# A change to a kernel

A Trainium2 kernel in Tile. Each change is traced through the code before it is run; then its result is given, and at the end why.

## The inputs

From the reference program:

~~~python
D_MODEL = 2048
BATCH = 1
SEQ = 256
DEPTH = 1
D_MIX = D_MODEL
GMLP_WIDTH = D_MIX // 2
GMLP_GROUP = 128
GMLP_HEADS = GMLP_WIDTH // GMLP_GROUP
CHUNK = 128
V_HEAD = 128
MLA_WIDTH = D_MIX - GMLP_WIDTH
MLA_HEADS = MLA_WIDTH // V_HEAD
QK_NOPE = 128
QK_ROPE = 64
Q_RANK = D_MODEL // 4
KV_RANK = D_MODEL // 8
IN_COLS = 2 * GMLP_WIDTH + Q_RANK + KV_RANK + QK_ROPE
D_FF = ((8 * D_MODEL // 3 + 255) // 256) * 256
Q_BLOCK = 128
ROPE_THETA = 10000.0
EPS = 1e-6
N_MOD = 9
kernel_name = "hybrid_gmlp_mla_macaron_adaln_encoder"
_first_inputs = setup_inputs
_narrow_inputs = setup_inputs
~~~

The reference program's inputs, by name, type and shape:

~~~text
x: float32 [1, 256, 2048]
c: float32 [1, 2048]
positions: int32 [1, 256]
w_ada: float32 [1, 2048, 18432]
b_ada: float32 [1, 18432]
ffn1_norm: float32 [1, 2048]
ffn1_w_gate: float32 [1, 2048, 5632]
ffn1_w_up: float32 [1, 2048, 5632]
ffn1_w_down: float32 [1, 5632, 2048]
mix_norm: float32 [1, 2048]
w_in: float32 [1, 2048, 2880]
gmlp_v_norm: float32 [1, 1024]
gmlp_w_s: float32 [1, 8, 128, 128]
gmlp_b_s: float32 [1, 8, 128]
q_lat_norm: float32 [1, 512]
w_uq: float32 [1, 512, 1536]
kv_lat_norm: float32 [1, 256]
w_ukv: float32 [1, 256, 2048]
q_nope_norm: float32 [1, 128]
q_rope_norm: float32 [1, 64]
k_nope_norm: float32 [1, 128]
k_rope_norm: float32 [1, 64]
out_norm_gmlp: float32 [1, 1024]
out_norm_mla: float32 [1, 1024]
w_out: float32 [1, 2048, 2048]
ffn2_norm: float32 [1, 2048]
ffn2_w_gate: float32 [1, 2048, 5632]
ffn2_w_up: float32 [1, 2048, 5632]
ffn2_w_down: float32 [1, 5632, 2048]
final_norm: float32 [1, 2048]
~~~

## The kernel

This version passes the check below. Parts that the changes do not touch are left out, as marked.

~~~python
import math
from contextlib import ExitStack
import concourse.bass as bass
import concourse.tile as tile
from concourse import mybir
from concourse._compat import with_exitstack
F32 = mybir.dt.float32
F32R = mybir.dt.float32r
I32 = mybir.dt.int32
AF = mybir.ActivationFunctionType
ALU = mybir.AluOpType
AX = mybir.AxisListType
PSUM = bass.MemoryType.PSUM
P = 128
D = 2048
T = 256
KT = D // P
FF = 5632
NPG = 22
HALF_PG = 11
FK = 22
GROUPS = (3, 3, 3, 3, 4)
PASSES = ((0, 1), (2,), (3,))
EARLY = 4 * len(PASSES[0])
ADA_UP1 = (0, 2, 4, 4, 1, 1, 4, 2, 2, 2, 4)
ADA_DOWN1 = (1, 1, 1, 1, 2, 1, 0, 0, 1, 2, 2, 0, 1, 0, 1, 1)
ADA_MIX = {
    "ckv": (2, 1, 0, 1), "v0": (0, 1, 0, 1), "v1": (1, 0, 0, 0),
# ... lines 29 to 31 left out
HEADS = 8
EPS = 1e-6
SCALE = (128 + 64) ** -0.5
SH1, SC1, G1, SH2, SC2, G2, SH3, SC3, G3 = range(9)
COLS = {}
_at = 0
# ... lines 38 to 46 left out
NCST = _at
NCST1 = COLS["mix_norm"][0]
def _parts(value, bits, n):
    out = []
    for _ in range(n - 1):
        e = math.floor(math.log2(value))
        q = 2.0 ** (e - bits + 1)
        part = math.floor(value / q) * q
        out.append(part)
        value -= part
    out.append(value)
    return out
TWO_PI_PARTS = _parts(2.0 * math.pi, 11, 4)
@with_exitstack
def encoder_layer(ctx: ExitStack, tc: tile.TileContext, xT, pos, cst, vnorm, w_ada, gu1k, gu1, dn1,
                  win_a, win_b, wuq, wukv, w_sT, wout, gu2, dn2, outT, *gu1g):
    nc = tc.nc
    dve, act, pe, pool, sync = nc.vector, nc.scalar, nc.tensor, nc.gpsimd, nc.sync
    const = ctx.enter_context(tc.tile_pool(name="const", bufs=1))
    rawp = ctx.enter_context(tc.tile_pool(name="rawp", bufs=5))
    splitp = ctx.enter_context(tc.tile_pool(name="splitp", bufs=4))
    nslot = ctx.enter_context(tc.tile_pool(name="nslot", bufs=1))
    tmp = ctx.enter_context(tc.tile_pool(name="tmp", bufs=2))
    psum = ctx.enter_context(tc.tile_pool(name="psum", bufs=4, space=PSUM))
    h = const.tile([P, KT, T], F32, name="h")
    cs1 = const.tile([P, NCST1], F32, name="cs1")
    cs2 = const.tile([P, NCST - NCST1], F32, name="cs2")
    cb = const.tile([P, D], F32, name="cb")
    mods = const.tile([P, 9, KT], F32, name="mods")
    stats = const.tile([P, 192], F32, name="stats")
    ones_d = const.tile([P, 1], F32, name="ones_d")
    ones_w = const.tile([P, 1], F32, name="ones_w")
    half_m = const.tile([P, 16], F32, name="half_m")
    cosn = const.tile([P, 2, 32], F32, name="cosn")
    sinn = const.tile([P, 2, 32], F32, name="sinn")
    def col(name, a=0, b=None):
        s, n = COLS[name]
        cs, s = (cs1, s) if s < NCST1 else (cs2, s - NCST1)
        return cs[:, s + a : s + (n if b is None else b)]
    ident = col("ident")
# ... lines 87 to 93 left out
    mark = {"stat": 0, "dve": None, "act": None}
    def stat(n):
        at = mark["stat"]
        mark["stat"] = at + n
        return stats[:, at : at + n]
    def bank(tag, name):
        return psum.tile([P, 512], F32, tag=tag, name=name)
    def mm(out, w, x, start, stop):
        return pe.matmul(out, w, x, start=start, stop=stop, skip_group_check=True)
    def mod_col(m, d, pieces=1, pinned=False):
        w = rawp.tile([P, D], F32, tag="raw", name=f"ada{m}_{d}")
        sync.dma_start(w, w_ada[m, d])
        def product():
            acc = mods[:, m, d : d + 1]
            for i in range(pieces):
                sl = slice(i * D // pieces, (i + 1) * D // pieces)
                dve.tensor_tensor_reduce(out=w[:, sl], in0=w[:, sl], in1=cb[:, sl], scale=0.5,
                                         scalar=acc if i else 0.0, op0=ALU.mult, op1=ALU.add, accum_out=acc)
# ... lines 112 to 114 left out
        else:
            product()
    def mod_end(m, d0, d1, kind, gain=None):
        v = mods[:, m, d0:d1]
        dve.tensor_tensor(v, v, b_ada[:, m, d0:d1], op=ALU.add)
        if kind == "scale":
            dve.scalar_tensor_tensor(v, v, 1.0, col(gain, d0, d1), op0=ALU.add, op1=ALU.mult)
        elif kind == "gate":
            dve.tensor_scalar(v, v, 0.25, None, op0=ALU.mult)
    plan = []
    for m, kind, gain, d0, d1 in ((SC2, "scale", "mix_norm", 0, KT), (SH2, "shift", None, 0, KT),
                                  (G2, "plain", None, 0, KT), (SC3, "scale", "ffn2_norm", 0, EARLY),
                                  (SH3, "shift", None, 0, EARLY)):
        plan += [(m, d, (m, d0, d1, kind, gain) if d == d1 - 1 else None) for d in range(d0, d1)]
    def ada(n, pieces=1):
        for _ in range(min(n, len(plan))):
            m, d, end = plan.pop(0)
            mod_col(m, d, pieces, True)
            if end:
                mod_end(*end)
    def split(src, n=D, cut=D // 2, second=None):
        raw = rawp.tile([P, D], F32, tag="raw", name="raw")
        sync.dma_start(raw[:, :n], src)
        out = []
        for a, b in ((0, cut), (cut, n)):
            hi = splitp.tile([P, D // 2], F32R, tag="hi", name="whi")[:, : b - a]
            lo = splitp.tile([P, D // 2], F32R, tag="lo", name="wlo")[:, : b - a]
            mark["act"] = act.copy(hi, raw[:, a:b])
            if a and second is not None:
                second.tensor_tensor(lo, raw[:, a:b], hi.bitcast(F32), op=ALU.subtract)
            else:
                mark["dve"] = dve.tensor_tensor(lo, raw[:, a:b], hi.bitcast(F32), op=ALU.subtract)
            out.append((hi, lo))
        return out
    def rstd(ss, n):
        r = stat(n)
        dve.tensor_scalar(ss, ss, EPS, None, op0=ALU.add)
        pool.tensor_tensor(r, ss, half_m[:, :n], op=ALU.pow)
        return r
    class RowNorm:
        def __init__(self, tiles):
            self.acc = tmp.tile([P, T], F32, tag="acc", name="acc")
            self.last = tiles - 1
        def add(self, d, src):
            if d == 0:
                act.activation(self.acc, src, AF.Square)
                return
            sq = tmp.tile([P, T], F32, tag="sq", name="sq")
            act.activation(sq, src, AF.Square)
            if d == self.last:
                self.sq = sq
            else:
                dve.tensor_tensor(self.acc, self.acc, sq, op=ALU.add)
        def done(self, weight, warm=False):
            ps = bank("aux", "ps_ss")
            for src, first in ((self.acc, True), (self.sq, False)):
                for t in range(2):
                    last = mm(ps[:, t : t + 1], src[:, t * P : t * P + P], weight, first and t == 0, not first)
                if warm and first:
                    keep_warm(last, 3)
            return spread(ps, last if warm else None)
    def keep_warm(after, n):
        idle = bank("aux", "idle")
        with tc.issue_after(after.ins):
            for _ in range(n):
                mm(idle[:, :P], ident, cb[:, :P], True, True)
    def spread(ps, warm=None):
# ... lines 182 to 190 left out
        if warm is not None:
            keep_warm(last, 4)
        return rb[:, :T]
    def new_n():
        return (nslot.tile([P, KT, T], F32R, tag="nh", name="nh"), nslot.tile([P, KT, T], F32R, tag="nl", name="nl"))
    def make_n(n, rb, d, sh, gs):
        nr = tmp.tile([P, T], F32, tag="nr", name="nr")
        s = mods[:, sh, d : d + 1]
        hi, lo = n[0][:, d], n[1][:, d]
        dve.scalar_tensor_tensor(nr, h[:, d], mods[:, gs, d : d + 1], rb, op0=ALU.mult, op1=ALU.mult)
        act.activation(hi, nr, AF.Identity, bias=s)
        dve.scalar_tensor_tensor(lo, nr, s, hi.bitcast(F32), op0=ALU.add, op1=ALU.subtract)
    def acc_of(banks, f):
        return banks[f // 2][:, (f % 2) * T : (f % 2) * T + T]
    def gu_chunk(w, banks, n, kt0, nk, first, last):
        kts = [range(kt0, kt0 + (nk + 1) // 2), range(kt0 + (nk + 1) // 2, kt0 + nk)]
        for (whi, wlo), ks in zip(w, kts):
            hi, lo = (x.rearrange("p (k f c) -> p k f c", k=len(ks), f=4) for x in (whi, wlo))
            for k, kt in enumerate(ks):
                for f in range(4):
                    o = acc_of(banks, f)
                    mm(o, hi[:, k, f], n[0][:, kt], first and kt == kt0 and f % 2 == 0, False)
                    mm(o, hi[:, k, f], n[1][:, kt], False, False)
            for k, kt in enumerate(ks):
                for f in range(4):
                    mm(acc_of(banks, f), lo[:, k, f], n[0][:, kt], False, last and kt == kt0 + nk - 1)
    def swiglu(ftmp, src, slot):
        g, u = src[:, :T], src[:, T:]
        th = ftmp.tile([P, T], F32, tag="th", name="th")
        s = ftmp.tile([P, T], F32, tag="sg", name="sg")
        a = ftmp.tile([P, T], F32, tag="a", name="a")
        act.activation(th, g, AF.Tanh, scale=0.5)
        dve.scalar_tensor_tensor(s, th, 1.0, g, op0=ALU.add, op1=ALU.mult)
        dve.tensor_tensor(a, s, u, op=ALU.mult)
        act.copy(slot[:, 0], a)
        dve.tensor_tensor(slot[:, 1], a, slot[:, 0].bitcast(F32), op=ALU.subtract)
    def ffn(gu, dn, n, gate, ada_pg, ada_dn, lead, groups, prep, norm, before_down=None):
        with tc.tile_pool(name="actp", bufs=1) as actp, tc.tile_pool(name="ftmp", bufs=2) as ftmp:
            def tag(pg):
                return "acc" if pg % 2 == 0 else "aux"
            def finish(pg, banks, slots):
                for j in range(2):
                    f = pg * 2 + j
                    slot = actp.tile([P, 2, T], F32R, tag=f"a{f % FK}", name=f"s{f}")
                    swiglu(ftmp, banks[j], slot)
                    slots.append(slot)
            def keep_part(part, pg, banks):
                for j in range(2):
                    f = pg * 2 + j
                    part[f] = actp.tile([P, 512], F32, tag=f"a{f % FK}", name=f"p{f}")
                    act.copy(part[f], banks[j])
            def take_part(part, pg, banks):
                for j in range(2):
                    act.copy(banks[j], part[pg * 2 + j])
            def in_passes(slots):
                part = {}
                for kgs in PASSES:
                    for pg in range(HALF_PG):
                        banks = [bank(tag(pg), "gu") for _ in range(2)]
                        for kg in kgs:
                            prep(kg, pg)
                            w = split(gu[pg, kg])
                            if kg and kg == kgs[0]:
                                take_part(part, pg, banks)
                            gu_chunk(w, banks, n, kg * 4, 4, kg == 0, kg == 3)
                        if kgs[-1] == 3:
                            finish(pg, banks, slots)
                        else:
                            keep_part(part, pg, banks)
            def grouped(slots):
                part = {}
                banks = [bank(tag(pg), "gu") for pg in range(4) for _ in range(2)]
                for kt in range(GROUPS[0]):
                    scale_n = prep(0, kt)
                    w = split(lead[kt], second=pool)
                    scale_n()
                    for half in range(2):
                        hi, lo = (x.rearrange("p (f c) -> p f c", f=8) for x in w[half])
                        for f in range(8):
                            o = acc_of(banks, half * 8 + f)
                            mm(o, hi[:, f], n[0][:, kt], kt == 0 and f % 2 == 0, False)
                            mm(o, hi[:, f], n[1][:, kt], False, False)
                        for f in range(8):
                            mm(acc_of(banks, half * 8 + f), lo[:, f], n[0][:, kt], False, kt == GROUPS[0] - 1)
                todo = []
                kt0 = 0
                for kg, nk in enumerate(GROUPS):
                    cuts = [0, nk] if nk <= 4 else [0, (nk + 1) // 2, nk]
                    for pg in range(0 if kg else 4, HALF_PG):
                        todo += [(kg, kt0, pg, a, b) for a, b in zip(cuts, cuts[1:])]
                    kt0 += nk
                def load(kg, kt0, pg, a, b):
                    if a == 0:
                        prep(kg, pg)
                    return split(groups[kg][pg][:, a * 512 : b * 512], (b - a) * 512, (b - a + 1) // 2 * 512)
                w = load(*todo[0])
                for pg in range(4):
                    keep_part(part, pg, banks[2 * pg : 2 * pg + 2])
                for i, (kg, kt0, pg, a, b) in enumerate(todo):
                    if a == 0:
                        banks = [bank(tag(pg), "gu") for _ in range(2)]
                        if kg:
                            take_part(part, pg, banks)
                    gu_chunk(w, banks, n, kt0 + a, b - a, kg == 0 and a == 0, b == GROUPS[kg])
                    if i + 1 < len(todo):
                        w = load(*todo[i + 1])
                    if b == GROUPS[kg]:
                        if kg < len(GROUPS) - 1:
                            keep_part(part, pg, banks)
                        else:
                            finish(pg, banks, slots)
            for half in range(2):
                pgs = range(half * HALF_PG, half * HALF_PG + HALF_PG)
                slots = []
                if half == 0:
                    (grouped if lead is not None else in_passes)(slots)
                else:
                    for i, pg in enumerate(pgs):
                        banks = [bank(tag(pg), "gu") for _ in range(2)]
                        for kg in range(4):
                            w = split(gu[pg - (HALF_PG if lead is not None else 0), kg])
                            if kg < ada_pg[half][i]:
                                ada(1)
                            gu_chunk(w, banks, n, kg * 4, 4, kg == 0, kg == 3)
                        finish(pg, banks, slots)
                for d in range(KT):
                    if half == 0 and before_down:
                        before_down(d)
                    o = bank("acc" if d % 2 else "aux", "dn")[:, :T]
                    for c2 in range(2):
                        w = split(dn[half, d, c2], 11 * P, 6 * P)
                        if c2 < ada_dn[half][d]:
                            ada(1)
                        for part_, k0 in ((0, 0), (1, 6)):
                            hi, lo = (x.rearrange("p (k c) -> p k c", c=P) for x in w[part_])
                            ks = range(6 if part_ == 0 else 5)
                            for k in ks:
                                a = slots[c2 * 11 + k0 + k]
                                mm(o, hi[:, k], a[:, 0], c2 == 0 and part_ == 0 and k == 0, False)
                                mm(o, hi[:, k], a[:, 1], False, False)
                            for k in ks:
                                mm(o, lo[:, k], slots[c2 * 11 + k0 + k][:, 0], False, c2 == 1 and k0 + k == 10)
                    dve.scalar_tensor_tensor(h[:, d], o, mods[:, gate, d : d + 1], h[:, d], op0=ALU.mult, op1=ALU.add)
                    if half == 1:
                        norm.add(d, h[:, d])
    with tc.tile_pool(name="ctmp", bufs=2) as ctmp:
        c = col("c")
        th = ctmp.tile([P, KT], F32, bufs=1, name="thc")
        act.activation(th, c, AF.Tanh, scale=0.5)
        dve.scalar_tensor_tensor(th, th, 1.0, c, op0=ALU.add, op1=ALU.mult)
        for q in range(4):
            ps = bank("acc", "ps_c")
            for k in range(4):
                kt = 4 * q + k
                mm(ps[:, k * P : k * P + P], th[:, kt : kt + 1].to_broadcast([P, P]), ident, True, True)
            act.copy(cb[:, 512 * q : 512 * q + 512], ps)
        acc = ctmp.tile([P, 4, T], F32, bufs=1, name="accx")
        for q in range(4):
            sq = acc if q == 0 else ctmp.tile([P, 4, T], F32, tag="sqx", name="sqx")
# ... lines 350 to 354 left out
        ps = bank("aux", "ps_x")
# ... lines 356 to 359 left out
    def rotary_tables(tmp):
        pi = const.tile([P, 2], I32, name="pi")
# ... lines 362 to 387 left out
    n1 = new_n()
    rb1 = tmp.tile([P, T], F32, tag="sq", name="rb1")
    act.copy(rb1, rb)
    def scale_shift(d):
        mod_end(SC1, d, d + 1, "scale", "ffn1_norm")
        mod_end(SH1, d, d + 1, "shift")
        make_n(n1, rb1, d, SH1, SC1)
    ahead = {}
    at = 0
    for kg, nk in enumerate(GROUPS[:-1]):
        at += nk
        pgs = range(4 if kg == 0 else 0, HALF_PG)
        jobs = [(m, d) for d in range(at, at + GROUPS[kg + 1]) for m in (SC1, SH1)]
        for i, pg in enumerate(pgs):
            ahead[kg, pg] = jobs[i * len(jobs) // len(pgs) : (i + 1) * len(jobs) // len(pgs)]
    lead_in = [True]
    def prep1(kg, pg):
        if lead_in[0]:
            mod_col(SC1, pg)
            mod_col(SH1, pg)
            lead_in[0] = pg < GROUPS[0] - 1
            return lambda: scale_shift(pg)
        if kg == 1 and pg == 0:
            sync.dma_start(cs2, cst[:, NCST1:])
        for m, d in ahead.get((kg, pg), ()):
            mod_col(m, d)
            if m == SH1:
                scale_shift(d)
    def gate_col(m):
        def load(d):
            mod_col(m, d, 1, True)
            mod_end(m, d, d + 1, "gate")
        return load
    none = [0] * KT
    norm = RowNorm(KT)
    ffn(gu1, dn1, n1, G1, (none, ADA_UP1), (none, ADA_DOWN1), gu1k, gu1g, prep1, norm, gate_col(G1))
    rb2 = norm.done(ones_d, True)
    n2 = new_n()
    with tc.tile_pool(name="mix", bufs=1) as mix, tc.tile_pool(name="mtmp", bufs=1) as mtmp:
        u = mix.tile([P, 2, 1024], F32, name="u")
        vg = mix.tile([P, 2, 1024], F32, name="vg")
        cqT = mix.tile([P, 2, 4, T], F32R, tag="cm", name="cqT")
        ckvT = mix.tile([P, 2, 2, T], F32R, name="ckvT")
        kpeT = mix.tile([P, T], F32, name="kpeT")
        kT = mix.tile([P, 8, T], F32, name="kT")
        vat = mix.tile([P, 2, 1024], F32, name="vat")
        def pair(tag, name, n=512):
            return [bank(tag, name)[:, :n] for _ in range(2)]
        def a_form(w, banks, lhs, kts, first, last):
            per = len(kts) // 2
            for half in range(2):
# ... lines 439 to 445 left out
                for i, kt in enumerate(ks):
                    for t in range(2):
                        mark["pe"] = mm(banks[t], lhs[0][:, kt, t * P : t * P + P], lo[:, i], False,
                                        last and half == 1 and i == per - 1)
        def proj(i, kg, banks, n_ada, prep=False):
            if prep:
                for d in range(kg * 4, kg * 4 + 4):
                    make_n(n2, rb2, d, SH2, SC2)
            w = split(win_a[i, kg])
            ada(n_ada)
            a_form(w, banks, n2, list(range(kg * 4, kg * 4 + 4)), kg == 0, kg == 3)
        def sumsq(src, acc, n, scratch):
            act.activation(scratch, src, AF.Square, scale=1.0 / math.sqrt(n), accum_out=acc)
        def transpose_split(src, kts, dst, gain):
            for k0 in range(0, kts, 2):
                ps = bank("aux", "tp")
# ... lines 462 to 471 left out
        def rotate(dst, x, heads):
            shp = [P, 2, heads, 32]
            ca, sa = cosn.unsqueeze(2).to_broadcast(shp), sinn.unsqueeze(2).to_broadcast(shp)
            x1, x2 = x[:, :, :, :32], x[:, :, :, 32:]
            p1, p2, p3, p4 = (mtmp.tile(shp, F32, tag=f"p{i}", name=f"p{i}") for i in range(4))
            dve.tensor_tensor(p1, x1, ca, op=ALU.mult)
            dve.tensor_tensor(p2, x2, sa, op=ALU.mult)
            dve.tensor_tensor(p3, x1, sa, op=ALU.mult)
            dve.tensor_tensor(p4, x2, ca, op=ALU.mult)
            dve.tensor_tensor(dst[:, :, :, :32], p1, p2, op=ALU.subtract)
            dve.tensor_tensor(dst[:, :, :, 32:], p3, p4, op=ALU.add)
        banks = pair("acc", "cq")
        for kg in range(4):
            proj(0, kg, banks, 0, True)
        rotary_tables(mix.tile([P, 2, 512], F32, tag="g", bufs=2, name="angles"))
        cq = mix.tile([P, 2, 512], F32, tag="g", bufs=2, name="cq")
# ... lines 488 to 493 left out
        banks = pair("acc", "ckv", 320)
        for kg in range(4):
# ... lines 496 to 499 left out
        ckv = mix.tile([P, 2, 512], F32, tag="g", bufs=2, name="ckv")
# ... lines 501 to 512 left out
        vn = mix.tile([P, 1024], F32, tag="pp", bufs=2, name="vn")
        wsT = mix.tile([P, 8, P], F32, tag="pp", bufs=2, name="wsT")
        ssv = stat(4)
        def gelu_v(i, banks):
            for t in range(2):
                v = vg[:, t, i * 512 : i * 512 + 512]
                act.activation(v, banks[t], AF.Gelu_apprx_tanh)
                sumsq(v, ssv[:, 2 * i + t : 2 * i + t + 1], 1024, u[:, t, i * 512 : i * 512 + 512])
        def gelu_u(i, banks):
            for t in range(2):
                act.activation(u[:, t, i * 512 : i * 512 + 512], banks[t], AF.Gelu_apprx_tanh)
        banks = pair("acc", "v0")
        for kg in range(4):
# ... lines 526 to 535 left out
        def kv_proj(w, g, name):
            banks = pair("aux", name)
            cols = slice(g * 512, g * 512 + 512)
            for i in range(2):
                for t in range(2):
                    tok = slice(t * P, t * P + P)
                    mm(banks[t], ckvT[:, 0, i, tok], w[i][0][:, cols], i == 0, False)
                    mm(banks[t], ckvT[:, 1, i, tok], w[i][0][:, cols], False, False)
            for i in range(2):
                for t in range(2):
                    mm(banks[t], ckvT[:, 0, i, t * P : t * P + P], w[i][1][:, cols], False, i == 1)
            return banks
        def k_group(w, g):
            banks = kv_proj(w, g, "kproj")
            kn = mix.tile([P, 2, 512], F32, tag="g", bufs=2, name="kn")
# ... lines 551 to 561 left out
        def k_flip(kn, g):
            for h0 in range(0, 4, 2):
                ps = bank("aux", "tpkn")
                for hd in range(2):
                    for t in range(2):
                        o = hd * T + t * P
                        pe.transpose(ps[:, o : o + P], kn[:, t, (h0 + hd) * P : (h0 + hd) * P + P], ident)
                act.activation(kT[:, g * 4 + h0 : g * 4 + h0 + 2].rearrange("p a b -> p (a b)"), ps, AF.Identity,
                               scale=col("k_nope_norm"))
        def v_group(w, g):
            banks = kv_proj(w, g, "vproj")
            for t in range(2):
                act.copy(vat[:, t, g * 512 : g * 512 + 512], banks[t])
        def q_group(g, tag="aux"):
# ... lines 576 to 578 left out
            qn = mix.tile([P, 2, 512], F32, tag="g", bufs=2, name="qn")
# ... lines 580 to 596 left out
        def q_flip(qn):
# ... lines 598 to 602 left out
            qT = mix.tile([P, 2, T], F32, tag="qT", bufs=2, name="qT")
# ... lines 604 to 607 left out
            qrT = mix.tile([P, T], F32, tag="qrT", bufs=2, name="qrT")
            act.copy(qrT, ps[:, :T])
            return qT, qrT
        banks = pair("acc", "v1")
# ... lines 612 to 628 left out
        banks = pair("acc", "u0")
        for kg in range(4):
# ... lines 631 to 635 left out
        def gate(i):
            for t in range(2):
                sl = slice(i * 512, i * 512 + 512)
                dve.tensor_tensor(u[:, t, sl], u[:, t, sl], vg[:, t, sl], op=ALU.mult)
                sumsq(u[:, t, sl], ssA[:, 2 * i + t : 2 * i + t + 1], 1024, vg[:, t, sl])
        def rstd2(ss):
            dve.tensor_tensor(ss[:, 0:2], ss[:, 0:2], ss[:, 2:4], op=ALU.add)
            return rstd(ss[:, 0:2], 2)
# ... lines 644 to 654 left out
        banks = pair("acc", "u1")
        qT = []
        for kg in range(4):
# ... lines 658 to 665 left out
        def a_rows():
            rA = rstd2(ssA)
            for i in range(2):
                for t in range(2):
                    sl = slice(i * 512, i * 512 + 512)
                    dve.tensor_scalar(u[:, t, sl], u[:, t, sl], rA[:, t : t + 1], None, op0=ALU.mult)
        def a_flip():
            mA = nslot.tile([P, KT, T], F32R, tag="nl", name="mA")
            transpose_split(u, 8, (mA[:, :8], mA[:, 8:]), "out_norm_gmlp")
            return mA
        mT = mix.tile([P, 8, T], F32, tag="cm", name="mT")
        norm_m = RowNorm(8)
        def scores(g, j):
# ... lines 679 to 688 left out
            pp = mix.tile([P, 2, 2, T], F32, tag="pp", bufs=2, name="pp")
# ... lines 690 to 696 left out
        def values(hd, pp, after):
# ... lines 698 to 708 left out
            norm_m.add(hd, mT[:, hd])
        def out_pair(part, dp, m, after=None):
            w = split(wout[part, dp])
            ada(ADA_MIX["outM" if part else "outA"][dp], 2)
# ... lines 713 to 755 left out
        mM = nslot.tile([P, KT, T], F32R, tag="nh", name="mM")
        for k in range(8):
            hr = tmp.tile([P, T], F32, tag="nr", name="hr")
# ... lines 759 to 763 left out
        out_pair(0, 7, mA)
        norm = RowNorm(KT)
        for dp in range(8):
            out_pair(1, dp, mM, norm.add)
        ada(len(plan))
    rb3 = norm.done(ones_d, True)
    n3 = new_n()
    rb3s = tmp.tile([P, T], F32, tag="acc", name="rb3s")
    ahead3 = {}
    cut = EARLY // 4
    chunks = [(kg, pg) for kgs in PASSES[:-1] for pg in range(HALF_PG) for kg in kgs][cut:]
    jobs = [(m, d) for d in range(EARLY, KT) for m in (SC3, SH3)]
    for i, at in enumerate(chunks):
        ahead3[at] = jobs[i * len(jobs) // len(chunks) : (i + 1) * len(jobs) // len(chunks)]
    def prep3(kg, pg):
        if pg == 0 and kg < cut:
            for d in range(kg * 4, kg * 4 + 4):
                make_n(n3, rb3, d, SH3, SC3)
            if kg == 0:
                act.copy(rb3s, rb3)
        for m, d in ahead3.get((kg, pg), ()):
            mod_col(m, d, 1, True)
            if m == SH3:
                mod_end(SC3, d, d + 1, "scale", "ffn2_norm")
                mod_end(SH3, d, d + 1, "shift")
                make_n(n3, rb3s, d, SH3, SC3)
    norm = RowNorm(KT)
    ffn(gu2, dn2, n3, G3, (none, none), (none, none), None, None, prep3, norm, gate_col(G3))
    rb = norm.done(ones_d)
    with tc.tile_pool(name="fin", bufs=1) as fin:
        o = fin.tile([P, KT, T], F32, name="o")
        rbs = fin.tile([P, T], F32, name="rbs")
        for d in range(KT):
            act.activation(h[:, d], h[:, d], AF.Identity, scale=col("final_norm", d, d + 1))
        for eng, a, b in ((dve, 0, 2), (pool, 12, 13), (dve, 2, 4), (pool, 13, 14), (dve, 4, 7), (pool, 14, 15),
# ... lines 799 to 804 left out
def _layout(inputs):
    import numpy as np
    a = {k: np.asarray(v) for k, v in inputs.items()}
    keep = np.ascontiguousarray
    def columns(v, n):
        return v.reshape(n, P).T
    def rows(v):
        return np.broadcast_to(v.reshape(1, -1), (P, v.size))
    def gate_up(g, u):
        w = np.stack([g.reshape(4, 4, P, NPG, 2, P), u.reshape(4, 4, P, NPG, 2, P)], axis=5)
        return keep(w.transpose(3, 0, 2, 1, 4, 5, 6).reshape(NPG, 4, P, D))
    def down(w):
        return keep(w.reshape(2, 2, 11, P, KT, P).transpose(0, 4, 1, 3, 2, 5).reshape(2, KT, 2, P, 11 * P))
    inv_freq = (10000.0 ** (-np.arange(0, 64, 2, dtype=np.float32) / np.float32(64))).astype(np.float32)
    cst = np.concatenate([
        np.eye(P, dtype=np.float32), columns(a["c"], 16), columns(a["b_ada"], 144), columns(a["ffn1_norm"], 16),
        columns(a["mix_norm"], 16), columns(a["ffn2_norm"], 16), columns(a["final_norm"], 16),
        columns(a["q_lat_norm"], 4), columns(a["kv_lat_norm"], 2),
        columns(a["q_nope_norm"], 1), columns(a["k_nope_norm"], 1), columns(a["out_norm_gmlp"], 8),
        columns(a["out_norm_mla"], 8), a["gmlp_b_s"][0].T, rows(a["q_rope_norm"]), rows(a["k_rope_norm"]),
        rows(np.concatenate([inv_freq, inv_freq])),
    ], axis=1)
    w_in = a["w_in"][0]
    parts = [w_in[:, 2048:2560], w_in[:, 1024:1536], w_in[:, 1536:2048], w_in[:, 0:512], w_in[:, 512:1024]]
    win_a = np.stack([p.reshape(4, 4, P, 512).transpose(0, 2, 1, 3).reshape(4, P, D) for p in parts])
    win_b = w_in[:, 2560:].reshape(4, 4, P, 320).transpose(0, 2, 1, 3).reshape(4, P, 1280)
    uq = a["w_uq"][0].reshape(4, P, 4, 2, 192)
    uq = np.concatenate([uq[..., :128].reshape(4, P, 4, 256), uq[..., 128:].reshape(4, P, 4, 128)], axis=-1)
    uq = uq.transpose(2, 1, 0, 3).reshape(4, P, 1536)
    ukv = a["w_ukv"][0].reshape(2, P, 8, 2, P).transpose(3, 1, 0, 2, 4).reshape(2, P, D)
    wout = a["w_out"][0].reshape(2, 8, P, 8, 2, P).transpose(0, 3, 2, 4, 1, 5).reshape(2, 8, P, D)
    gu1 = gate_up(a["ffn1_w_gate"][0], a["ffn1_w_up"][0])
    k_major = gu1[:HALF_PG].reshape(HALF_PG, 4, P, 4, 512).transpose(1, 3, 0, 2, 4).reshape(KT, HALF_PG, P, 512)
    gu1k = keep(k_major[: GROUPS[0], :4].transpose(0, 2, 1, 3).reshape(GROUPS[0], P, D))
    starts = np.cumsum((0,) + GROUPS)
    gu1g = {
        f"gu1_{g}": keep(k_major[starts[g] : starts[g + 1]].transpose(1, 2, 0, 3).reshape(HALF_PG, P, GROUPS[g] * 512))
        for g in range(len(GROUPS))
    }
    return {
        "xT": keep(a["x"][0].T.reshape(KT, P, T).transpose(1, 0, 2)),
        "pos": keep(a["positions"].reshape(2, P).T),
        "cst": keep(cst),
        "vnorm": keep(rows(a["gmlp_v_norm"])),
        "w_ada": keep(a["w_ada"][0].reshape(D, 9, KT, P).transpose(1, 2, 3, 0)),
        "gu1k": gu1k,
        "gu1": keep(gu1[HALF_PG:]),
        "dn1": down(a["ffn1_w_down"][0]),
        "win_a": keep(win_a),
        "win_b": keep(win_b),
        "wuq": keep(uq),
        "wukv": keep(ukv),
        "w_sT": keep(a["gmlp_w_s"][0].transpose(2, 0, 1)),
        "wout": keep(wout),
        "gu2": gate_up(a["ffn2_w_gate"][0], a["ffn2_w_up"][0]),
        "dn2": down(a["ffn2_w_down"][0]),
        **gu1g,
    }
def kernel(**inputs):
    import numpy as _np
    import concourse.bacc as _bacc
    import concourse.tile as _tile
    from concourse import mybir as _mybir
    from concourse.bass_utils import run_bass_kernel_spmd as _run
    nc = _bacc.Bacc("TRN2", target_bir_lowering=False, num_devices=1)
    arrays, args = {}, []
    for name, a in _layout(inputs).items():
        arrays[f"in_{name}_dram"] = a
        args.append(nc.dram_tensor(f"in_{name}_dram", a.shape, _mybir.dt.from_np(a.dtype), kind="ExternalInput").ap())
    out = nc.dram_tensor("out_0_dram", (P, KT, T), F32, kind="ExternalOutput").ap()
    with _tile.TileContext(nc) as tc:
        encoder_layer(tc, *args[:16], out, *args[16:])
    r = _run(nc, [arrays], core_ids=[0])
    got = r.results[0]["out_0_dram"]
    return _np.ascontiguousarray(got.transpose(1, 0, 2).reshape(D, T).T.reshape(1, T, D))
~~~

## The check

Each version is built for the chip and then run in the instruction-level simulator with its race detector on. The run must end, and the outputs must be finite and agree with the reference within bounds. A version can fail by a data race, a semaphore race, a deadlock, NaN or inf, wrong values, a read of memory that it has not written, or a refusal by the build. The simulator fills memory that was never written with NaN and refuses most reads of bytes that still belong to an earlier tile. Tile gives a tile its slot at its first write; tiles of one tag take their slots in the order in which the code first writes them, while other ready work may be reordered; a deadlock over slots is found when the kernel is built.

## Change 1, to the kernel above

~~~diff
--- before.py
+++ after.py
@@ -1,5 +1,6 @@
 import math
 from contextlib import ExitStack
+from functools import partial
 import concourse.bass as bass
 import concourse.tile as tile
 from concourse import mybir
@@ -17,12 +18,11 @@
 KT = D // P
 FF = 5632
 NPG = 22
-HALF_PG = 11
-FK = 22
+FIRST = 14
 GROUPS = (3, 3, 3, 3, 4)
 PASSES = ((0, 1), (2,), (3,))
 EARLY = 4 * len(PASSES[0])
-ADA_UP1 = (0, 2, 4, 4, 1, 1, 4, 2, 2, 2, 4)
+ADA_UP1 = (0, 2, 4, 4, 4, 4, 4, 4)
 ADA_DOWN1 = (1, 1, 1, 1, 2, 1, 0, 0, 1, 2, 2, 0, 1, 0, 1, 1)
 ADA_MIX = {
     "ckv": (2, 1, 0, 1), "v0": (0, 1, 0, 1), "v1": (1, 0, 0, 0),
@@ -58,8 +58,8 @@
     return out
 TWO_PI_PARTS = _parts(2.0 * math.pi, 11, 4)
 @with_exitstack
-def encoder_layer(ctx: ExitStack, tc: tile.TileContext, xT, pos, cst, vnorm, w_ada, gu1k, gu1, dn1,
-                  win_a, win_b, wuq, wukv, w_sT, wout, gu2, dn2, outT, *gu1g):
+def encoder_layer(ctx: ExitStack, tc: tile.TileContext, outT, *, xT, pos, cst, vnorm, w_ada, gu1k, gu1, dn1a,
+                  dn1b, win_a, win_b, wuq, wukv, w_sT, wout, gu2, dn2a, dn2b, **gu1g):
     nc = tc.nc
     dve, act, pe, pool, sync = nc.vector, nc.scalar, nc.tensor, nc.gpsimd, nc.sync
     const = ctx.enter_context(tc.tile_pool(name="const", bufs=1))
@@ -200,63 +200,87 @@
         dve.scalar_tensor_tensor(nr, h[:, d], mods[:, gs, d : d + 1], rb, op0=ALU.mult, op1=ALU.mult)
         act.activation(hi, nr, AF.Identity, bias=s)
         dve.scalar_tensor_tensor(lo, nr, s, hi.bitcast(F32), op0=ALU.add, op1=ALU.subtract)
-    def acc_of(banks, f):
-        return banks[f // 2][:, (f % 2) * T : (f % 2) * T + T]
+    def token(t):
+        return slice(t * P, t * P + P)
     def gu_chunk(w, banks, n, kt0, nk, first, last):
         kts = [range(kt0, kt0 + (nk + 1) // 2), range(kt0 + (nk + 1) // 2, kt0 + nk)]
         for (whi, wlo), ks in zip(w, kts):
-            hi, lo = (x.rearrange("p (k f c) -> p k f c", k=len(ks), f=4) for x in (whi, wlo))
+            hi, lo = (x.rearrange("p (k c) -> p k c", k=len(ks)) for x in (whi, wlo))
             for k, kt in enumerate(ks):
-                for f in range(4):
-                    o = acc_of(banks, f)
-                    mm(o, hi[:, k, f], n[0][:, kt], first and kt == kt0 and f % 2 == 0, False)
-                    mm(o, hi[:, k, f], n[1][:, kt], False, False)
+                for t in range(2):
+                    mm(banks[t], n[0][:, kt, token(t)], hi[:, k], first and kt == kt0, False)
+                    mm(banks[t], n[1][:, kt, token(t)], hi[:, k], False, False)
             for k, kt in enumerate(ks):
-                for f in range(4):
-                    mm(acc_of(banks, f), lo[:, k, f], n[0][:, kt], False, last and kt == kt0 + nk - 1)
-    def swiglu(ftmp, src, slot):
+                for t in range(2):
+                    mark["gu"] = mm(banks[t], n[0][:, kt, token(t)], lo[:, k], False, last and kt == kt0 + nk - 1)
+    def swiglu(ftmp, src):
         g, u = src[:, :T], src[:, T:]
         th = ftmp.tile([P, T], F32, tag="th", name="th")
         s = ftmp.tile([P, T], F32, tag="sg", name="sg")
-        a = ftmp.tile([P, T], F32, tag="a", name="a")
+        a = ftmp.tile([P, T], F32, tag="a", bufs=4, name="a")
         act.activation(th, g, AF.Tanh, scale=0.5)
         dve.scalar_tensor_tensor(s, th, 1.0, g, op0=ALU.add, op1=ALU.mult)
         dve.tensor_tensor(a, s, u, op=ALU.mult)
-        act.copy(slot[:, 0], a)
-        dve.tensor_tensor(slot[:, 1], a, slot[:, 0].bitcast(F32), op=ALU.subtract)
+        return a
     def ffn(gu, dn, n, gate, ada_pg, ada_dn, lead, groups, prep, norm, before_down=None):
         with tc.tile_pool(name="actp", bufs=1) as actp, tc.tile_pool(name="ftmp", bufs=2) as ftmp:
             def tag(pg):
                 return "acc" if pg % 2 == 0 else "aux"
+            flips = []
             def finish(pg, banks, slots):
-                for j in range(2):
-                    f = pg * 2 + j
-                    slot = actp.tile([P, 2, T], F32R, tag=f"a{f % FK}", name=f"s{f}")
-                    swiglu(ftmp, banks[j], slot)
-                    slots.append(slot)
+                a = [swiglu(ftmp, banks[t]) for t in range(2)]
+                slot = actp.tile([P, 2, 2, T], F32R, tag=f"a{pg % FIRST}", name=f"s{pg}")
+                slots += [(slot[:, 0, j], slot[:, 1, j]) for j in range(2)]
+                def flip():
+                    ps = bank(tag(pg), "tps")
+                    with tc.issue_after(mark["gu"].ins):
+                        for j in range(2):
+                            for t in range(2):
+                                o = j * T + t * P
+                                pe.matmul(ps[:, o : o + P], a[t][:, j * P : j * P + P], ident, start=o == 0, stop=True,
+                                          is_transpose=True, skip_group_check=True)
+                    hi, lo = (slot[:, i].rearrange("p a b -> p (a b)") for i in range(2))
+                    act.copy(hi, ps)
+                    dve.tensor_tensor(lo, ps, hi.bitcast(F32), op=ALU.subtract)
+                flips.append(flip)
+            def turn(n=1):
+                for _ in range(min(n, len(flips))):
+                    flips.pop(0)()
             def keep_part(part, pg, banks):
-                for j in range(2):
-                    f = pg * 2 + j
-                    part[f] = actp.tile([P, 512], F32, tag=f"a{f % FK}", name=f"p{f}")
-                    act.copy(part[f], banks[j])
+                part[pg] = actp.tile([P, 2, 512], F32, tag=f"a{pg % FIRST}", name=f"p{pg}")
+                for t in range(2):
+                    act.copy(part[pg][:, t], banks[t])
             def take_part(part, pg, banks):
-                for j in range(2):
-                    act.copy(banks[j], part[pg * 2 + j])
+                for t in range(2):
+                    act.copy(banks[t], part[pg][:, t])
+            def run(steps, part, slots):
+                def begin(pg, kt0, nk, opens, load, more):
+                    w = load()
+                    if not opens:
+                        return w, banks
+                    new = [bank(tag(pg), "gu") for _ in range(2)]
+                    if kt0:
+                        take_part(part, pg, new)
+                    return w, new
+                banks = None
+                w, banks = begin(*steps[0])
+                for i, (pg, kt0, nk, opens, load, more) in enumerate(steps):
+                    gu_chunk(w, banks, n, kt0, nk, kt0 == 0, kt0 + nk == KT)
+                    if not opens or nk == 4:
+                        turn()
+                    old = banks
+                    if i + 1 < len(steps):
+                        w, banks = begin(*steps[i + 1])
+                    if kt0 + nk == KT:
+                        finish(pg, old, slots)
+                    elif not more:
+                        keep_part(part, pg, old)
             def in_passes(slots):
-                part = {}
-                for kgs in PASSES:
-                    for pg in range(HALF_PG):
-                        banks = [bank(tag(pg), "gu") for _ in range(2)]
-                        for kg in kgs:
-                            prep(kg, pg)
-                            w = split(gu[pg, kg])
-                            if kg and kg == kgs[0]:
-                                take_part(part, pg, banks)
-                            gu_chunk(w, banks, n, kg * 4, 4, kg == 0, kg == 3)
-                        if kgs[-1] == 3:
-                            finish(pg, banks, slots)
-                        else:
-                            keep_part(part, pg, banks)
+                def load(pg, kg):
+                    prep(kg, pg)
+                    return split(gu[pg, kg])
+                run([(pg, kg * 4, 4, kg == kgs[0], partial(load, pg, kg), kg != kgs[-1])
+                     for kgs in PASSES for pg in range(FIRST) for kg in kgs], {}, slots)
             def grouped(slots):
                 part = {}
                 banks = [bank(tag(pg), "gu") for pg in range(4) for _ in range(2)]
@@ -265,71 +289,66 @@
                     w = split(lead[kt], second=pool)
                     scale_n()
                     for half in range(2):
-                        hi, lo = (x.rearrange("p (f c) -> p f c", f=8) for x in w[half])
-                        for f in range(8):
-                            o = acc_of(banks, half * 8 + f)
-                            mm(o, hi[:, f], n[0][:, kt], kt == 0 and f % 2 == 0, False)
-                            mm(o, hi[:, f], n[1][:, kt], False, False)
-                        for f in range(8):
-                            mm(acc_of(banks, half * 8 + f), lo[:, f], n[0][:, kt], False, kt == GROUPS[0] - 1)
-                todo = []
+                        hi, lo = (x.rearrange("p (f c) -> p f c", f=2) for x in w[half])
+                        for f in range(2):
+                            for t in range(2):
+                                o = banks[half * 4 + f * 2 + t]
+                                mm(o, n[0][:, kt, token(t)], hi[:, f], kt == 0, False)
+                                mm(o, n[1][:, kt, token(t)], hi[:, f], False, False)
+                        for f in range(2):
+                            for t in range(2):
+                                mm(banks[half * 4 + f * 2 + t], n[0][:, kt, token(t)], lo[:, f], False, False)
+                def load(kg, pg, a, b):
+                    if a == 0:
+                        prep(kg, pg)
+                    w = split(groups[kg][pg][:, a * 512 : b * 512], (b - a) * 512, (b - a + 1) // 2 * 512)
+                    if kg == 0 and pg == 4:
+                        for q in range(4):
+                            keep_part(part, q, banks[2 * q : 2 * q + 2])
+                    return w
+                steps = []
                 kt0 = 0
                 for kg, nk in enumerate(GROUPS):
                     cuts = [0, nk] if nk <= 4 else [0, (nk + 1) // 2, nk]
-                    for pg in range(0 if kg else 4, HALF_PG):
-                        todo += [(kg, kt0, pg, a, b) for a, b in zip(cuts, cuts[1:])]
+                    for pg in range(0 if kg else 4, FIRST):
+                        steps += [(pg, kt0 + a, b - a, a == 0, partial(load, kg, pg, a, b), b < nk)
+                                  for a, b in zip(cuts, cuts[1:])]
                     kt0 += nk
-                def load(kg, kt0, pg, a, b):
-                    if a == 0:
-                        prep(kg, pg)
-                    return split(groups[kg][pg][:, a * 512 : b * 512], (b - a) * 512, (b - a + 1) // 2 * 512)
-                w = load(*todo[0])
-                for pg in range(4):
-                    keep_part(part, pg, banks[2 * pg : 2 * pg + 2])
-                for i, (kg, kt0, pg, a, b) in enumerate(todo):
-                    if a == 0:
-                        banks = [bank(tag(pg), "gu") for _ in range(2)]
-                        if kg:
-                            take_part(part, pg, banks)
-                    gu_chunk(w, banks, n, kt0 + a, b - a, kg == 0 and a == 0, b == GROUPS[kg])
-                    if i + 1 < len(todo):
-                        w = load(*todo[i + 1])
-                    if b == GROUPS[kg]:
-                        if kg < len(GROUPS) - 1:
-                            keep_part(part, pg, banks)
-                        else:
-                            finish(pg, banks, slots)
+                run(steps, part, slots)
+            def rest(slots):
+                def load(pg, kg):
+                    w = split(gu[pg - (FIRST if lead is not None else 0), kg])
+                    if kg < ada_pg[pg - FIRST]:
+                        ada(1)
+                    return w
+                run([(pg, kg * 4, 4, kg == 0, partial(load, pg, kg), kg < 3)
+                     for pg in range(FIRST, NPG) for kg in range(4)], {}, slots)
             for half in range(2):
-                pgs = range(half * HALF_PG, half * HALF_PG + HALF_PG)
                 slots = []
-                if half == 0:
+                if half:
+                    rest(slots)
+                else:
                     (grouped if lead is not None else in_passes)(slots)
-                else:
-                    for i, pg in enumerate(pgs):
-                        banks = [bank(tag(pg), "gu") for _ in range(2)]
-                        for kg in range(4):
-                            w = split(gu[pg - (HALF_PG if lead is not None else 0), kg])
-                            if kg < ada_pg[half][i]:
-                                ada(1)
-                            gu_chunk(w, banks, n, kg * 4, 4, kg == 0, kg == 3)
-                        finish(pg, banks, slots)
+                chunks, size = ((2, FIRST), (1, 2 * (NPG - FIRST)))[half]
+                cut = (size + 1) // 2
                 for d in range(KT):
                     if half == 0 and before_down:
                         before_down(d)
                     o = bank("acc" if d % 2 else "aux", "dn")[:, :T]
-                    for c2 in range(2):
-                        w = split(dn[half, d, c2], 11 * P, 6 * P)
-                        if c2 < ada_dn[half][d]:
-                            ada(1)
-                        for part_, k0 in ((0, 0), (1, 6)):
+                    for c2 in range(chunks):
+                        w = split(dn[half][d, c2], size * P, cut * P)
+                        if half and not c2 and ada_dn[d]:
+                            ada(ada_dn[d])
+                        for part_, (k0, k1) in enumerate(((0, cut), (cut, size))):
                             hi, lo = (x.rearrange("p (k c) -> p k c", c=P) for x in w[part_])
-                            ks = range(6 if part_ == 0 else 5)
-                            for k in ks:
-                                a = slots[c2 * 11 + k0 + k]
-                                mm(o, hi[:, k], a[:, 0], c2 == 0 and part_ == 0 and k == 0, False)
-                                mm(o, hi[:, k], a[:, 1], False, False)
-                            for k in ks:
-                                mm(o, lo[:, k], slots[c2 * 11 + k0 + k][:, 0], False, c2 == 1 and k0 + k == 10)
+                            for k in range(k0, k1):
+                                a = slots[c2 * size + k]
+                                mm(o, hi[:, k - k0], a[0], c2 == 0 and k == 0, False)
+                                mark["gu"] = mm(o, hi[:, k - k0], a[1], False, False)
+                            if part_:
+                                turn()
+                            for k in range(k0, k1):
+                                mm(o, lo[:, k - k0], slots[c2 * size + k][0], False, c2 == chunks - 1 and k == size - 1)
                     dve.scalar_tensor_tensor(h[:, d], o, mods[:, gate, d : d + 1], h[:, d], op0=ALU.mult, op1=ALU.add)
                     if half == 1:
                         norm.add(d, h[:, d])
@@ -396,7 +415,7 @@
     at = 0
     for kg, nk in enumerate(GROUPS[:-1]):
         at += nk
-        pgs = range(4 if kg == 0 else 0, HALF_PG)
+        pgs = range(4 if kg == 0 else 0, FIRST)
         jobs = [(m, d) for d in range(at, at + GROUPS[kg + 1]) for m in (SC1, SH1)]
         for i, pg in enumerate(pgs):
             ahead[kg, pg] = jobs[i * len(jobs) // len(pgs) : (i + 1) * len(jobs) // len(pgs)]
@@ -420,7 +439,7 @@
         return load
     none = [0] * KT
     norm = RowNorm(KT)
-    ffn(gu1, dn1, n1, G1, (none, ADA_UP1), (none, ADA_DOWN1), gu1k, gu1g, prep1, norm, gate_col(G1))
+    ffn(gu1, (dn1a, dn1b), n1, G1, ADA_UP1, ADA_DOWN1, gu1k, [gu1g[f"gu1_{g}"] for g in range(len(GROUPS))], prep1, norm, gate_col(G1))
     rb2 = norm.done(ones_d, True)
     n2 = new_n()
     with tc.tile_pool(name="mix", bufs=1) as mix, tc.tile_pool(name="mtmp", bufs=1) as mtmp:
@@ -771,10 +790,10 @@
     rb3s = tmp.tile([P, T], F32, tag="acc", name="rb3s")
     ahead3 = {}
     cut = EARLY // 4
-    chunks = [(kg, pg) for kgs in PASSES[:-1] for pg in range(HALF_PG) for kg in kgs][cut:]
+    steps = [(kg, pg) for kgs in PASSES[:-1] for pg in range(FIRST) for kg in kgs][cut:]
     jobs = [(m, d) for d in range(EARLY, KT) for m in (SC3, SH3)]
-    for i, at in enumerate(chunks):
-        ahead3[at] = jobs[i * len(jobs) // len(chunks) : (i + 1) * len(jobs) // len(chunks)]
+    for i, at in enumerate(steps):
+        ahead3[at] = jobs[i * len(jobs) // len(steps) : (i + 1) * len(jobs) // len(steps)]
     def prep3(kg, pg):
         if pg == 0 and kg < cut:
             for d in range(kg * 4, kg * 4 + 4):
@@ -788,7 +807,7 @@
                 mod_end(SH3, d, d + 1, "shift")
                 make_n(n3, rb3s, d, SH3, SC3)
     norm = RowNorm(KT)
-    ffn(gu2, dn2, n3, G3, (none, none), (none, none), None, None, prep3, norm, gate_col(G3))
+    ffn(gu2, (dn2a, dn2b), n3, G3, none, none, None, None, prep3, norm, gate_col(G3))
     rb = norm.done(ones_d)
     with tc.tile_pool(name="fin", bufs=1) as fin:
         o = fin.tile([P, KT, T], F32, name="o")
@@ -811,10 +830,12 @@
     def rows(v):
         return np.broadcast_to(v.reshape(1, -1), (P, v.size))
     def gate_up(g, u):
-        w = np.stack([g.reshape(4, 4, P, NPG, 2, P), u.reshape(4, 4, P, NPG, 2, P)], axis=5)
+        w = np.stack([g.reshape(4, 4, P, NPG, 2, P), u.reshape(4, 4, P, NPG, 2, P)], axis=4)
         return keep(w.transpose(3, 0, 2, 1, 4, 5, 6).reshape(NPG, 4, P, D))
-    def down(w):
-        return keep(w.reshape(2, 2, 11, P, KT, P).transpose(0, 4, 1, 3, 2, 5).reshape(2, KT, 2, P, 11 * P))
+    def down(name, w):
+        w = w.reshape(2 * NPG, P, KT, P)
+        a, b = w[: 2 * FIRST].reshape(2, FIRST, P, KT, P), w[2 * FIRST :].reshape(1, 2 * (NPG - FIRST), P, KT, P)
+        return {name + x: keep(v.transpose(3, 0, 2, 1, 4).reshape(KT, len(v), P, -1)) for x, v in (("a", a), ("b", b))}
     inv_freq = (10000.0 ** (-np.arange(0, 64, 2, dtype=np.float32) / np.float32(64))).astype(np.float32)
     cst = np.concatenate([
         np.eye(P, dtype=np.float32), columns(a["c"], 16), columns(a["b_ada"], 144), columns(a["ffn1_norm"], 16),
@@ -834,11 +855,11 @@
     ukv = a["w_ukv"][0].reshape(2, P, 8, 2, P).transpose(3, 1, 0, 2, 4).reshape(2, P, D)
     wout = a["w_out"][0].reshape(2, 8, P, 8, 2, P).transpose(0, 3, 2, 4, 1, 5).reshape(2, 8, P, D)
     gu1 = gate_up(a["ffn1_w_gate"][0], a["ffn1_w_up"][0])
-    k_major = gu1[:HALF_PG].reshape(HALF_PG, 4, P, 4, 512).transpose(1, 3, 0, 2, 4).reshape(KT, HALF_PG, P, 512)
+    k_major = gu1[:FIRST].reshape(FIRST, 4, P, 4, 512).transpose(1, 3, 0, 2, 4).reshape(KT, FIRST, P, 512)
     gu1k = keep(k_major[: GROUPS[0], :4].transpose(0, 2, 1, 3).reshape(GROUPS[0], P, D))
     starts = np.cumsum((0,) + GROUPS)
     gu1g = {
-        f"gu1_{g}": keep(k_major[starts[g] : starts[g + 1]].transpose(1, 2, 0, 3).reshape(HALF_PG, P, GROUPS[g] * 512))
+        f"gu1_{g}": keep(k_major[starts[g] : starts[g + 1]].transpose(1, 2, 0, 3).reshape(FIRST, P, GROUPS[g] * 512))
         for g in range(len(GROUPS))
     }
     return {
@@ -848,8 +869,8 @@
         "vnorm": keep(rows(a["gmlp_v_norm"])),
         "w_ada": keep(a["w_ada"][0].reshape(D, 9, KT, P).transpose(1, 2, 3, 0)),
         "gu1k": gu1k,
-        "gu1": keep(gu1[HALF_PG:]),
-        "dn1": down(a["ffn1_w_down"][0]),
+        "gu1": keep(gu1[FIRST:]),
+        **down("dn1", a["ffn1_w_down"][0]),
         "win_a": keep(win_a),
         "win_b": keep(win_b),
         "wuq": keep(uq),
@@ -857,7 +878,7 @@
         "w_sT": keep(a["gmlp_w_s"][0].transpose(2, 0, 1)),
         "wout": keep(wout),
         "gu2": gate_up(a["ffn2_w_gate"][0], a["ffn2_w_up"][0]),
-        "dn2": down(a["ffn2_w_down"][0]),
+        **down("dn2", a["ffn2_w_down"][0]),
         **gu1g,
     }
 def kernel(**inputs):
@@ -867,13 +888,13 @@
     from concourse import mybir as _mybir
     from concourse.bass_utils import run_bass_kernel_spmd as _run
     nc = _bacc.Bacc("TRN2", target_bir_lowering=False, num_devices=1)
-    arrays, args = {}, []
+    arrays, args = {}, {}
     for name, a in _layout(inputs).items():
         arrays[f"in_{name}_dram"] = a
-        args.append(nc.dram_tensor(f"in_{name}_dram", a.shape, _mybir.dt.from_np(a.dtype), kind="ExternalInput").ap())
+        args[name] = nc.dram_tensor(f"in_{name}_dram", a.shape, _mybir.dt.from_np(a.dtype), kind="ExternalInput").ap()
     out = nc.dram_tensor("out_0_dram", (P, KT, T), F32, kind="ExternalOutput").ap()
     with _tile.TileContext(nc) as tc:
-        encoder_layer(tc, *args[:16], out, *args[16:])
+        encoder_layer(tc, out, **args)
     r = _run(nc, [arrays], core_ids=[0])
     got = r.results[0]["out_0_dram"]
     return _np.ascontiguousarray(got.transpose(1, 0, 2).reshape(D, T).T.reshape(1, T, D))
~~~

### Trace

1. The diff, in order.
   - Constants: `FIRST = 14` replaces `HALF_PG`; `ADA_UP1` shrinks to 8 entries; `FK` goes.
   - Signature: keyword inputs, `dn1a/dn1b`, `dn2a/dn2b`, `**gu1g`.
   - `gu_chunk`: activations become stationary, weights moving; two [P, 512] banks, one per token block.
   - `swiglu` returns `a` (4 buffers). `finish` allocates `s{pg}` as [P, 2, 2, T] on tag `a{pg % 14}` and queues a `flip`; `turn` runs it.
   - `keep_part`/`take_part`: one [P, 2, 512] tile per pg.
   - `run` drives `in_passes`, `grouped` and `rest`.
   - Down: chunks (2, 14) and (1, 16), with `turn()` inside.
   - Prep job lists use `FIRST`; host layouts `gate_up`, `down`, `gu1k`, `gu1g` and the argument dictionary change.

2. Host names. `_layout` yields `dn1a`, `dn1b` and `dn2a`, `dn2b` through `**down(...)`, and `gu1_0` to `gu1_4`. Every other key matches a keyword parameter, and the five `gu1_*` keys fall into `**gu1g`. The list `[gu1g[f"gu1_{g}"] ...]` restores order. This closes.

3. Weight layout. `axis=4` puts gate/up before the pair index, so a 512-wide k block reads gate f0, gate f1, up f0, up f1. With tokens on partitions, `src[:, :T]` is gate for 256 features and `src[:, T:]` is up. For `down`, w becomes 44 blocks of 128 rows; the first 28 are cut as (2, 14) and the last 16 as (1, 16). After the transpose a row block is [P, size*P] with k outer and c inner, which agrees with `"p (k c) -> p k c"`. A 14*128 = 1792 row and a 16*128 = 2048 row both fit the 2048-column `raw`; halves of 7*128 and 8*128 fit the 1024-column split tiles. This closes.

4. Space. `actp` is 14 * 4096 = 57344 bytes and `ftmp` is 2*1024 + 2*1024 + 4*1024 = 8192, in all 65536 bytes per partition. Does this outgrow the passing peak? The unchanged `mix` pool holds u, vg, cqT, kT, vat at 8192 each (40960), ckvT 4096, kpeT 1024, g 8192, pp 8192, qT 4096 and qrT 2048, which is 68608 before `mtmp`. The ffn pools stand on the same outer pools and are smaller, so space closes.

5. New PE operands. In `gu_chunk`, `n[0][:, kt, token(t)]` is [128, 128] stationary and `hi[:, k]` is [128, 512] moving, both F32R; the output is exactly one 2 KiB bank, legal by the PSUM page of the Trainium skill. The first product into each bank has start at kt 0 only. The transposes take F32 `a[t]` blocks and `ident`, with F32 out. The lo subtraction reads one PSUM input and one SBUF input. These are legal.

6. Seeded accumulation. Does `take_part` followed by `start=False` add? The Trainium skill's PSUM page says engine writes leave the bits and the matmul adds where the bit is set. The eight lead banks are written at all 512 columns. In group 4, a recycled bank may have held `tps`: the o == 0 transpose clears the bank's bits, and the four F32 transposes then set them across 4*128 = 512 columns, as that page states for fp32 transposes. `in_passes` starts with full-width `start` writes for 14 pgs on both tags. This holds on the stated facts.

7. PSUM slots. Lead: pgs 0 to 3 take four acc and four aux banks. `load` at (kg 0, pg 4) emits all four `keep_part` calls before `begin` makes new banks. Later, two gu banks of pg, then two of pg+1 on the other tag, then `tps` of pg, then two of pg+2: within four per tag, the releasing reads are emitted before later needs. `mark["gu"]` is set by the chunk before each flip. No cycle shows.

8. Flip timing in half 0. `run` calls `turn()` after each chunk and `finish` after that. Group 4 has nk = 4, so pg 12's flip is emitted after pg 13's chunk, and pg 13's flip is still queued when `run` returns. In down at d = 0, c2 = 0 reads `slots[0]` to `slots[13]`, which are pgs 0 to 6. The `turn()` at part 1 then emits pg 13's flip, and c2 = 1 reads `slots[14]` to `slots[27]`, pgs 7 to 13, afterwards. Half 0 is ordered.

9. Flip timing in half 1: does the same margin exist? `rest` has 8 * 4 = 32 steps. `finish(20)` comes after step (20, kg 3), and its flip is emitted at (21, kg 0). Three further turns find an empty list. After (21, kg 3), `turn()` finds nothing and `finish(21)` queues pg 21's flip. `run` returns with `flips` holding that one entry. The only writers of `s21` are in that flip: `act.copy(hi, ps)` and the subtraction into `lo`.

10. Down in half 1: `chunks, size = 1, 16`, `cut = 8`. At d = 0, c2 = 0, part 0 reads `slots[0..7]`, pgs 14 to 17, and `if part_:` skips the turn. Part 1 runs `for k in range(k0, k1)` with k = 8 to 15 first: `mm(o, hi[:, k - k0], a[0], ...)` and `mark["gu"] = mm(o, hi[:, k - k0], a[1], ...)`. At k = 14 and 15, `slots[14]` and `slots[15]` are the two halves of `s21`. Only after that loop does `turn()` emit the flip that first writes `s21`.

11. Could another line write `s21` earlier? `slot` is created in `finish(21)` and reached only through the flip and `slots`. Half 1 makes no parts, since every kg before 3 has `more` true. `split`, `ada` and `dve` lines in between do not touch it. Could Tile reorder the write ahead? Dependencies follow the traced order, so the read is no reader of a later write; the flip would become a write after that read. With one chunk there is no second c2 to absorb the delay, unlike step 8.

12. What the read finds. Tag `a7` (21 % 14) has one slot, last held by `s7`. `s21` has no slot at its read, because Tile assigns it at the first write. So the four products at k = 14 and 15 address a tile with no data of its own: unwritten or the earlier tile's bytes. This occurs on every schedule and already in FFN 1.

13. Remaining places. `ada_pg[pg - FIRST]` indexes 0 to 7 of eight entries; `ada_dn[d]` has 16; `none` has 16. The `a` tag's four buffers hold two live pairs, and the old pair's transposes are emitted before a third pair. These close. `mod_col` is partly left out; its unseen branch is not relied on.

14. Forecast: the first and only certain fault is the read of `s21` in half 1's down at d = 0, before the flip. The likely report is a read of memory not written for that tile. A build-time complaint over the same unwritten tile is the nearest alternative.

Verdict before the run: it reads memory that it has not written, or goes out of bounds (chance of passing: 4 in 100).

### Result

The version read memory that it had not written, or went out of bounds.

~~~text
RuntimeError: Attempt to read data for sbuf tensor s21_6211 (id: 990) accessed memory that's potentially conflicting with
  - s7_2757 (line 232, id: 505)
~~~

## Trying a fix

Steps 9 to 12 found this fault: `s21_6211` (id 990) is the tile read, and `s7_2757` (line 232, id 505) is the earlier holder of tag `a7`. The repair must emit the queued flip before part 1 reads `slots[14]`, so `turn()` belongs in part 0.

~~~diff
--- before.py
+++ after.py
@@ -346,5 +346,5 @@
                                 mm(o, hi[:, k - k0], a[0], c2 == 0 and k == 0, False)
                                 mark["gu"] = mm(o, hi[:, k - k0], a[1], False, False)
-                            if part_:
+                            if not part_:
                                 turn()
                             for k in range(k0, k1):
~~~

In half 1, part 0 reads only pgs 14 to 17, then `turn()` writes `s21` before part 1. In half 0, part 0 reads pgs 0 to 3, so the flip of pg 13 merely comes earlier. `mark["gu"]` is already set by part 0. `tps` takes one more `aux` bank beside `o` and the two finished banks, within four. The remaining risk is a later fault in numbers or slots that the stopped run never reached. Chance of passing: 88 in 100.

The patched version passed the check.

The run confirms that the patched version passes; it was not run on a chip. The patch cures the fault: the flip of pg 21 is emitted, with both its writes, ahead of the part 1 products. The transposes now stand behind the `hi` products of part 0. The same line also moves the flip of pg 13 in half 0, which was already ordered. No other printed place needs mending.

## Why change 1 failed

The rule that decides the case is the check's own: a tile gets its slot at its first write, and most reads of bytes that still belong to an earlier tile are refused, this one among them. Before the change `finish` wrote each slot itself through `swiglu`, so none was unwritten when down began. By the code a chip would be harmed too: the products would take stale activations of another group (not run).

The trace in hindsight. Steps 9 to 12 decided it, and they hold. Step 12's "unwritten or the earlier tile's bytes" is settled as the earlier tile's bytes, reported by the simulator and not by the build. Step 8 says that `run` calls `turn()` after each chunk; the line `if not opens or nk == 4:` skips the three-block chunks of groups 0 to 3, which changes nothing, since no flip is queued before group 4. Step 7's slot order is supported by the pass of the patched version, which leaves those lines unchanged and moves only the last flip of each half.

To carry over. When a tile's write is deferred into a queued closure, count the closures left when the producing loop ends, and check for each one left that it is emitted before the first consumer of its tile. Do so for each chunking, here two chunks of 14 against one of 16.
